# A change to a kernel

A Trainium2 kernel in Tile for eight cores. Each change is traced through the code before it is run; then its result is given, and at the end why.

## The reference

~~~python
import jax, jax.numpy as jnp
from jax import lax
import numpy as np
D_MODEL = 1024
BATCH = 1
SEQ = 1024
DEPTH = 1
CONV_DIM = D_MODEL
CONV_KERNEL = 31
POOL_DIM = D_MODEL
POOL_WINDOWS = (2, 4, 8, 16)
N_POOL_GROUPS = len(POOL_WINDOWS)
POOL_GROUP_DIM = POOL_DIM // N_POOL_GROUPS
POOL_OUT_GROUP_DIM = D_MODEL // N_POOL_GROUPS
D_FF = 2816
FFN_KERNEL = 3
IN_COLS = 2 * CONV_DIM + POOL_DIM + 2 * D_MODEL
EPS = 1e-6
kernel_name = "hybrid_gated_conformer_pool_block"
def rmsnorm(x, g):
    xf = x.astype(jnp.float32)
    y = xf * lax.rsqrt(jnp.mean(xf * xf, axis=-1, keepdims=True) + EPS)
    return (y * g.astype(jnp.float32)).astype(x.dtype)
def layernorm(x, g, b):
    xf = x.astype(jnp.float32)
    mu = jnp.mean(xf, axis=-1, keepdims=True)
    var = jnp.mean(jnp.square(xf - mu), axis=-1, keepdims=True)
    y = (xf - mu) * lax.rsqrt(var + EPS)
    return (y * g.astype(jnp.float32) + b.astype(jnp.float32)).astype(x.dtype)
def causal_dwconv(x, w, b):
    k, c = w.shape
    xp = jnp.pad(x, ((0, 0), (k - 1, 0), (0, 0)))
    y = lax.conv_general_dilated(
        xp, w[:, None, :].astype(x.dtype), window_strides=(1,), padding="VALID",
        dimension_numbers=("NWC", "WIO", "NWC"), feature_group_count=c)
    return y + b
def conformer_conv_branch(val, gate, dw_w, dw_b, ln_g, ln_b, w_out):
    u = val * jax.nn.sigmoid(gate)
    u = causal_dwconv(u, dw_w, dw_b)
    u = layernorm(u, ln_g, ln_b)
    u = jax.nn.silu(u)
    return jnp.einsum("bsc,cd->bsd", u, w_out)
def pool_branch(u, w_groups, scale):
    b, s, _ = u.shape
    uf = u.astype(jnp.float32).reshape(b, s, N_POOL_GROUPS, POOL_GROUP_DIM)
    cs = jnp.cumsum(uf, axis=1)
    pos1 = jnp.arange(1, s + 1, dtype=jnp.float32)[None, :, None]
    outs = []
    for g, w in enumerate(POOL_WINDOWS):
        c = cs[:, :, g]
        lag = jnp.pad(c[:, : s - w], ((0, 0), (w, 0), (0, 0)))
        cnt = jnp.minimum(pos1, float(w))
        outs.append((c - lag) / cnt - uf[:, :, g])
    pooled = jnp.stack(outs, axis=2).astype(u.dtype)
    y = jnp.einsum("bsgc,gcd->bsgd", pooled, w_groups).reshape(b, s, D_MODEL)
    return y * scale
def gdfn(h, w_up, dw_w, dw_b, w_down):
    u = jnp.einsum("bsd,df->bsf", h, w_up)
    u = causal_dwconv(u, dw_w, dw_b)
    a, g = jnp.split(u, 2, axis=-1)
    return jnp.einsum("bsf,fd->bsd", jax.nn.gelu(a) * g, w_down)
def setup_float32(seed: int = 0) -> dict:
    key = jax.random.key(0)
    ks = jax.random.split(key, 20)
    f32 = jnp.float32
    nrm = lambda k, shape: jax.random.normal(k, shape, f32)
    L, D = DEPTH, D_MODEL
    return {
        "x": nrm(ks[0], (BATCH, SEQ, D)),
        "w_in": nrm(ks[1], (L, D, IN_COLS)) * D ** -0.5,
        "b_in": nrm(ks[2], (L, IN_COLS)) * 0.02,
        "conv_dw_w": nrm(ks[3], (L, CONV_KERNEL, CONV_DIM)) * CONV_KERNEL ** -0.5,
        "conv_dw_b": nrm(ks[4], (L, CONV_DIM)) * 0.02,
        "conv_ln_g": 1.0 + 0.05 * nrm(ks[5], (L, CONV_DIM)),
        "conv_ln_b": 0.02 * nrm(ks[6], (L, CONV_DIM)),
        "conv_w_out": nrm(ks[7], (L, CONV_DIM, D)) * CONV_DIM ** -0.5,
        "pool_w": nrm(ks[8], (L, N_POOL_GROUPS, POOL_GROUP_DIM, POOL_OUT_GROUP_DIM)) * POOL_GROUP_DIM ** -0.5,
        "pool_scale": 1.0 + 0.05 * nrm(ks[9], (L, D)),
        "mix_w_out": nrm(ks[10], (L, D, D)) * D ** -0.5,
        "norm_mix": 1.0 + 0.05 * nrm(ks[11], (L, D)),
        "ffn_w_up": nrm(ks[12], (L, D, 2 * D_FF)) * D ** -0.5,
        "ffn_dw_w": nrm(ks[13], (L, FFN_KERNEL, 2 * D_FF)) * FFN_KERNEL ** -0.5,
        "ffn_dw_b": nrm(ks[14], (L, 2 * D_FF)) * 0.02,
        "ffn_w_down": nrm(ks[15], (L, D_FF, D)) * D_FF ** -0.5,
        "norm_ffn": 1.0 + 0.05 * nrm(ks[16], (L, D)),
        "norm_final": 1.0 + 0.05 * nrm(ks[17], (D,)),
    }
def reference_float32(x, w_in, b_in, conv_dw_w, conv_dw_b, conv_ln_g, conv_ln_b, conv_w_out,
              pool_w, pool_scale, mix_w_out, norm_mix, ffn_w_up, ffn_dw_w, ffn_dw_b,
              ffn_w_down, norm_ffn, norm_final):
    c0 = CONV_DIM
    c1 = 2 * CONV_DIM
    c2 = c1 + POOL_DIM
    c3 = c2 + D_MODEL
    for l in range(DEPTH):
        h = rmsnorm(x, norm_mix[l])
        proj = jnp.einsum("bsd,dc->bsc", h, w_in[l]) + b_in[l]
        conv_val, conv_gate = proj[..., :c0], proj[..., c0:c1]
        pool_in = proj[..., c1:c2]
        gate_a = jax.nn.sigmoid(proj[..., c2:c3])
        gate_b = jax.nn.sigmoid(proj[..., c3:])
        ya = conformer_conv_branch(conv_val, conv_gate, conv_dw_w[l], conv_dw_b[l],
                                   conv_ln_g[l], conv_ln_b[l], conv_w_out[l])
        yb = pool_branch(pool_in, pool_w[l], pool_scale[l])
        merged = gate_a * ya + gate_b * yb
        x = x + jnp.einsum("bsd,de->bse", merged, mix_w_out[l])
        h = rmsnorm(x, norm_ffn[l])
        x = x + gdfn(h, ffn_w_up[l], ffn_dw_w[l], ffn_dw_b[l], ffn_w_down[l])
    return rmsnorm(x, norm_final)
_drawn_inputs = setup_float32
def setup_float32(seed=0):
    import zlib
    import numpy as np
    out = dict(_drawn_inputs(seed))
    spreads = {}
    factors = {'b_in': 6.445,
     'conv_dw_b': 4.413,
     'conv_ln_g': 2.858,
     'conv_ln_b': 8.0,
     'ffn_dw_b': 4.066,
     'pool_scale': 3.492,
     'norm_ffn': 2.711}
    for name, (base, spread) in spreads.items():
        noise = np.random.default_rng([zlib.crc32(name.encode()), seed]).standard_normal(out[name].shape)
        drawn = base * np.exp(spread * noise) if base else spread * noise
        out[name] = __import__('jax').numpy.asarray(drawn.astype(out[name].dtype))
    for name, factor in factors.items():
        out[name] = (out[name] * factor).astype(out[name].dtype)
    return out
def setup_inputs():
    return {k: jnp.asarray(v).astype(jnp.bfloat16) for k, v in setup_float32(0).items()}
def reference(**inputs):
    out = reference_float32(**{k: v.astype(jnp.float32) for k, v in inputs.items()})
    return jax.tree.map(lambda v: v.astype(jnp.bfloat16), out)
~~~

## The kernel

This version passes the check below.

~~~python
import concourse.bass as bass
from concourse import mybir
BF = mybir.dt.bfloat16
F32 = mybir.dt.float32
ACT = mybir.ActivationFunctionType
ALU = mybir.AluOpType
ENG = mybir.EngineType
GROUPS = [list(range(8))]
EPS = 1e-6
T = 1024
D = 1024
KW = 31
NS = 36
FS = 352
FB = [(0, 128), (128, 128), (256, 96)]
MESH = ("core_a", "core_b", "hbm")
def input_shard_spec():
    return {
        "x": (None, MESH, None),
        "conv_dw_w": (None, None, MESH),
        "conv_dw_b": (None, MESH),
        "ffn_w_down": (None, MESH, None),
    }
def kernel(tc, ins, outs):
    with (
        tc.sbuf_pool(name="sb", bufs=1) as sb,
        tc.sbuf_pool(name="wk", bufs=2) as wk,
        tc.psum_pool(name="ps", bufs=8) as psp,
        tc.manual_schedule(),
    ):
        _body(tc, tc.nc, ins, outs[0], ins["x"][0], sb, wk, psp)
def _body(tc, nc, ins, out, x, sb, wk, psp):
    def bank(shape, name, dt=F32):
        return psp.tile(shape, dt, tag="ps", name=name)
    epsx = sb.tile([128, 2], F32, name="epsx")
    nc.vector.memset(epsx[:, 0:1], D * EPS)
    nc.vector.memset(epsx[:, 1:2], EPS)
    dum = sb.tile([128, 8], F32, name="dum")
    def preload(func, col, src=None):
        src = epsx[:, 0:1] if src is None else src
        p = src.shape[0]
        nc.scalar.activation(dum[0:p, col:col + 1], src, func, scale=0.0, bias=epsx[0:p, 0:1])
    xo = sb.tile([128, D], BF, name="xo")
    nc.sync.dma_start(out=xo[:], in_=x[:, :])
    va0 = sb.tile([8, 128], BF, name="va0")
    nc.scalar.dma_start(out=va0[:], in_=ins["norm_mix"][0].rearrange("(k p) -> k p", p=128))
    cw = sb.tile([KW, 128], BF, name="cw")
    nc.scalar.dma_start(out=cw[:], in_=ins["conv_dw_w"][0])
    preload(ACT.Sqrt, 0)
    pid_s = nc.sync.partition_id()
    w_in = ins["w_in"][0].rearrange("(k p) n -> p k n", p=128)
    w_own = [sb.tile([128, 8, 128], BF, name=f"wown{j}") for j in range(3)]
    def load_w(j):
        nc.sync.dma_start(out=w_own[j][:], in_=w_in[:, :, bass.ds(pid_s * 128 + j * 1024, 128)])
    load_w(1)
    load_w(0)
    va1 = sb.tile([6, 128], BF, name="va1")
    b3 = ins["b_in"][0, 0:3072].rearrange("(j r p) -> j r p", r=8, p=128)
    b2 = ins["b_in"][0, 3072:5120].rearrange("(r j p) -> r j p", r=8, p=128)
    nc.sync.dma_start(out=va1[0:3, :], in_=b3[:, bass.ds(pid_s, 1), :].rearrange("j o p -> (j o) p"))
    nc.sync.dma_start(out=va1[3:5, :], in_=b2[bass.ds(pid_s, 1), :, :].rearrange("o j p -> (o j) p"))
    nc.sync.dma_start(out=va1[5:6, :], in_=ins["conv_dw_b"][:])
    load_w(2)
    ident = sb.tile([128, 128], BF, name="ident")
    nc.gpsimd.memset(ident[:], 0.0)
    nc.gpsimd.affine_select(
        out=ident[:], in_=ident[:], compare_op=ALU.not_equal, fill=1.0, base=0,
        pattern=[[-1, 128]], channel_multiplier=1,
    )
    ident32 = sb.tile([128, 128], BF, name="ident32")
    nc.vector.tensor_scalar_mul(ident32[:], ident[:], 32.0)
    identf = sb.tile([128, 128], F32, name="identf")
    nc.vector.tensor_copy(identf[:], ident[:])
    onesm = sb.tile([128, 128], BF, name="onesm")
    nc.vector.memset(onesm[:], 1.0 / 1024.0)
    onesf = sb.tile([128, 128], F32, name="onesf")
    nc.vector.memset(onesf[:], 1.0)
    nhalf = sb.tile([128, 2], F32, name="nhalf")
    nc.vector.memset(nhalf[:], -0.5)
    hT = [sb.tile([128, 8, 2, 128], BF, name=f"hT{q}", tag=f"hT{q}") for q in range(4)]
    u_ph = sb.tile([128, 4, 256], BF, name="u_ph")
    u4 = sb.tile([128, 4, 264], BF, name="u4")
    nc.vector.memset(u4[:, :, 0:8], 0.0)
    snd_p = sb.tile([128, 8, 144], BF, name="snd_p")
    snd_u = sb.tile([128, 8, 128], BF, name="snd_u")
    snd_g = sb.tile([128, 8, 2, 128], BF, name="snd_g")
    rcv_p = sb.tile([128, 8, 144], BF, name="rcv_p")
    rcv_u = sb.tile([128, 8, 128], BF, name="rcv_u")
    rcv_g = sb.tile([128, 8, 2, 128], BF, name="rcv_g")
    nc.vector.memset(snd_p[:, 0, 0:16], 0.0)
    et = sb.tile([128, 4, NS, 32], BF, name="et", tag="et")
    va_t = sb.tile([128, 8], F32, name="va_t")
    va_b = sb.tile([128, 6], F32, name="va_b")
    def to_columns(dst, src, n):
        pt = bank([128, 64], "ps_t", BF)
        nc.tensor.transpose(pt[:, 0:n], src[0:n, :], ident[0:n, 0:n])
        nc.vector.tensor_copy(dst[:, 0:n], pt[:, 0:n])
    def norm_send(cc, src, ssum, gcol, hs, dst, sems, nm):
        sr = sb.tile([128, 2], F32, name=f"sr{nm}")
        nc.scalar.activation(sr[:, 0:1], ssum, ACT.Sqrt, bias=epsx[:, 0:1])
        nc.vector.reciprocal(sr[:, 1:2], sr[:, 0:1])
        dt = sb.tile([128, 128], BF, name=f"diag{nm}")
        nc.vector.tensor_scalar_mul(dt[:], ident32[:], sr[:, 1:2])
        pss = []
        for q in range(4):
            ps = bank([128, 2, 128], "ps_x")
            for kk in range(2):
                k = 2 * q + kk
                nc.tensor.matmul(
                    ps[:, kk, :], lhsT=src[:, 128 * k:128 * k + 128], rhs=dt[:], start=True, stop=True
                )
            pss.append(ps)
        for q in range(4):
            nc.vector.tensor_scalar_mul(hs[q][:, 0, :], pss[q][:, 0, :], gcol(2 * q))
            nc.scalar.activation(hs[q][:, 1, :], pss[q][:, 1, :], ACT.Copy, scale=gcol(2 * q + 1))
            cc.remote_dma_broadcast_einops(
                dst[q][:], hs[q][:], remote_sem=sems[q], repeat="R p k t -> S p R k t"
            )
        for q in range(4):
            cc.wait_inc(sems[q], 16, acquire=[dst[q][:]])
    def rhs_h(k, h):
        return hT[k // 2][:, 4 * h:4 * h + 4, k % 2, :]
    def proj(lhs, h, name):
        ps = bank([128, 512], name)
        for k in range(8):
            nc.tensor.matmul(ps[:], lhsT=lhs(k), rhs=rhs_h(k, h), start=(k == 0), stop=(k == 7))
        return ps
    def uout(h, pg, pv):
        sg = wk.tile([128, 512], BF, name="sg", tag="sg")
        nc.scalar.activation(sg[:], pg[:], ACT.Sigmoid, bias=va_b[:, 1:2])
        nc.vector.scalar_tensor_tensor(
            out=u_ph[:, :, 128 * h:128 * h + 128].rearrange("p q m -> p m q"),
            in0=pv[:].rearrange("p (m q) -> p m q", q=4), scalar=va_b[:, 0:1],
            in1=sg[:].rearrange("p (m q) -> p m q", q=4), op0=ALU.add, op1=ALU.mult,
        )
    def build_taps():
        cwr = sb.tile([KW, 4, 4, 32], BF, name="cwr")
        nc.vector.tensor_copy(
            cwr[:], cw[:].rearrange("k (g c) -> k g c", g=4).unsqueeze(2).to_broadcast([KW, 4, 4, 32])
        )
        rev = sb.tile([KW, 39], BF, name="rev")
        nc.gpsimd.memset(rev[:], 0.0)
        nc.gpsimd.affine_select(
            out=rev[:], in_=rev[:], compare_op=ALU.not_equal, fill=1.0, base=-33,
            pattern=[[1, 39]], channel_multiplier=1,
        )
        mk = sb.tile([128, 32], BF, name="mk")
        nc.gpsimd.tensor_tensor(mk[:], ident[:, 0:32], ident[:, 32:64], ALU.add)
        nc.gpsimd.tensor_tensor(mk[:], mk[:], ident[:, 64:96], ALU.add)
        nc.gpsimd.tensor_tensor(mk[:], mk[:], ident[:, 96:128], ALU.add)
        ps = bank([128, 4, 39], "ps_w")
        for g in range(4):
            nc.tensor.matmul(
                ps[:, g, :], lhsT=cwr[:, g, :, :].rearrange("k q c -> k (q c)"), rhs=rev[:],
                start=True, stop=True,
            )
        wt = sb.tile([128, 4, NS], F32, name="wt")
        for q in range(4):
            sl = slice(32 * q, 32 * q + 32)
            nc.vector.tensor_copy(wt[sl, :, :], ps[sl, :, 3 - q:39 - q])
        for g in range(4):
            nc.gpsimd.tensor_tensor(
                et[:, g, :, :], mk[:].unsqueeze(1).to_broadcast([128, NS, 32]),
                wt[:, g, :].unsqueeze(2).to_broadcast([128, NS, 32]), ALU.mult,
            )
        return mk
    def shuffle_in(h):
        ps = bank([128, 4, 128], "ps_si")
        for g in range(4):
            for q in range(4):
                nc.tensor.matmul(
                    ps[32 * q:32 * q + 32, g, :], lhsT=ident[:, 32 * g:32 * g + 32],
                    rhs=u_ph[:, q, 128 * h:128 * h + 128], start=True, stop=True, skip_group_check=True,
                )
        nc.vector.tensor_copy(u4[:, 0:2, 8 + 128 * h:136 + 128 * h], ps[:, 0:2, :])
        nc.scalar.copy(u4[:, 2:4, 8 + 128 * h:136 + 128 * h], ps[:, 2:4, :])
    def conv(h):
        ps = bank([128, 4, 128], "ps_c")
        for g in range(4):
            for j in range(9):
                nc.tensor.matmul(
                    ps[:, g, :], lhsT=et[:, g, 4 * j:4 * j + 4, :].rearrange("p s c -> p (s c)"),
                    rhs=u4[:, g, 8 + 128 * h - j:136 + 128 * h - j], start=(j == 0), stop=(j == 8),
                )
        y4 = wk.tile([128, 4, 128], BF, name="y4", tag="y4")
        nc.vector.tensor_copy(y4[:, 0:2, :], ps[:, 0:2, :])
        nc.scalar.copy(y4[:, 2:4, :], ps[:, 2:4, :])
        return y4
    def shuffle_out(h, y4):
        ps = bank([128, 4, 128], "ps_so")
        for p in range(4):
            for g in range(4):
                nc.tensor.matmul(
                    ps[32 * g:32 * g + 32, p, :], lhsT=ident[:, 32 * p:32 * p + 32],
                    rhs=y4[:, g, :], start=True, stop=True, skip_group_check=True,
                )
        nc.vector.tensor_scalar_add(
            snd_u[:, 4 * h:4 * h + 4, :].rearrange("c s (m p) -> c (s m) p", p=4),
            ps[:].rearrange("c p m -> c m p"), va_b[:, 5:6],
        )
    def pool_corr():
        corr = sb.tile([128, 8, 4, 16], F32, name="corr")
        io = sb.tile([128, 16], F32, name="io")
        nc.gpsimd.iota(io[:], pattern=[[1, 16]], base=1, channel_multiplier=0, allow_small_or_imprecise_dtypes=True)
        nc.gpsimd.memset(corr[:], 1.0)
        for g in range(4):
            w = float(2 << g)
            nc.vector.tensor_scalar(corr[:, 0, g, :], io[:], w, 1.0 / w, op0=ALU.min, op1=ALU.mult)
            nc.vector.reciprocal(corr[:, 0, g, :], corr[:, 0, g, :])
        pid_v = nc.vector.partition_id()
        cor = sb.tile([128, 4, 16], F32, name="cor")
        nc.vector.tensor_copy(cor[:], corr[:, bass.ds(pid_v, 1), :, :].rearrange("p o g t -> p (o g) t"))
        return cor
    def pool_sums():
        sums = []
        prev = rcv_p
        for g in range(4):
            sh = 1 << g
            n = 8 - 2 * g
            lo = 2 * sh - 1
            cur = sb.tile([128, n, 144], F32, name=f"sum{g}", tag=f"sum{g}")
            off = 0 if g == 0 else 2
            nc.gpsimd.tensor_tensor(
                cur[:, :, lo:144], prev[:, off:off + n, lo:144], prev[:, off:off + n, lo - sh:144 - sh], ALU.add
            )
            sums.append(cur)
            prev = cur
        return sums
    def pool_fix(sums):
        for g in range(4):
            nc.gpsimd.tensor_tensor(
                sums[g][:, 0:2, 16:32], sums[g][:, 0:2, 16:32],
                cor[:, g, :].unsqueeze(1).to_broadcast([128, 2, 16]), ALU.mult
            )
    def pool_out(g):
        nc.vector.scalar_tensor_tensor(
            out=pooled[:, 2 * g:2 * g + 2, :], in0=sums[g][:, 0:2, 16:144], scalar=1.0 / (2 << g),
            in1=rcv_p[:, 2 * g:2 * g + 2, 16:144], op0=ALU.mult, op1=ALU.subtract,
        )
    with tc.collective(
        replica_groups=GROUPS, shared_outs=[t[:] for t in hT] + [rcv_p[:], rcv_u[:], rcv_g[:]], sems=7
    ) as cc:
        to_columns(va_t, va0, 8)
        ss = sb.tile([128, 1], F32, name="ss")
        junk = wk.tile([128, D], BF, name="junk", tag="junk")
        nc.scalar.activation(junk[:], xo[:], ACT.Square, accum_out=ss[:])
        hs0 = [sb.tile([128, 2, 128], BF, name=f"hsa{q}", tag=f"hs{q}") for q in range(4)]
        norm_send(cc, xo, ss[:], lambda k: va_t[:, k:k + 1], hs0, hT, cc.sems[0:4], "a")
        to_columns(va_b, va1, 6)
        mk = build_taps()
        cor = pool_corr()
        preload(ACT.Sigmoid, 1, hs0[3][:, 1, 0:1])
        pgv = [[bank([128, 512], "ps_gv") for h in range(2)] for j in range(2)]
        for k in range(8):
            for j in (1, 0):
                for h in range(2):
                    nc.tensor.matmul(
                        pgv[j][h][:], lhsT=w_own[j][:, k, :], rhs=rhs_h(k, h), start=(k == 0), stop=(k == 7)
                    )
        vb = sb.tile([24, 128], BF, name="vb")
        w_gab = sb.tile([128, 8, 256], BF, name="w_gab")
        w_p = sb.tile([128, 4, 2, 256], BF, name="w_p")
        ps_b = sb.tile([128, D], BF, name="ps_b")
        w_u = sb.tile([128, 8, 2, FS], BF, name="w_u")
        w_d = sb.tile([128, 3, D], BF, name="w_d")
        vf = sb.tile([4, 2, FS], BF, name="vf")
        gfr = sb.tile([128, 256], BF, name="gfr")
        nc.vector.tensor_copy(w_gab[0:1, 0, 0:1], hT[3][0:1, 7, 1, 0:1])
        nc.sync.dma_start(out=w_gab[:], in_=w_in[:, :, bass.ds(pid_s * 256 + 3072, 256)])
        for i, n in enumerate(("conv_ln_g", "conv_ln_b", "norm_ffn")):
            nc.sync.dma_start(out=vb[8 * i:8 * i + 8, :], in_=ins[n][0].rearrange("(k p) -> k p", p=128))
        def load_full(t, name, parts):
            v = ins[name][0].rearrange("(k p) n -> p k n", p=128)
            n = 8 // parts
            for h in range(parts):
                nc.sync.dma_start(out=t[:, n * h:n * h + n, :], in_=v[:, n * h:n * h + n, :])
        nc.sync.dma_start(out=w_p[:], in_=ins["pool_w"][0].rearrange("g (k p) n -> p g k n", p=128))
        nc.sync.dma_start(out=ps_b[:], in_=ins["pool_scale"][0:1, :].to_broadcast([128, D]))
        w_o = sb.tile([128, 8, D], BF, name="w_o", tag="w_o")
        load_full(w_o, "conv_w_out", 4)
        w_m = sb.tile([128, 8, D], BF, name="w_m", tag="w_m")
        for j in range(2):
            nc.sync.dma_start(out=vf[0:3, j, :], in_=ins["ffn_dw_w"][0, :, bass.ds(pid_s * FS + 2816 * j, FS)])
            nc.sync.dma_start(out=vf[3:4, j, :], in_=ins["ffn_dw_b"][:, bass.ds(pid_s * FS + 2816 * j, FS)])
        for e in range(4):
            nc.sync.dma_start(
                out=gfr[32 * e:32 * e + 32, :],
                in_=ins["norm_final"][256 * e:256 * e + 256].unsqueeze(0).to_broadcast([32, 256]),
            )
        def load_ffn():
            up_v = ins["ffn_w_up"][0].rearrange("(k p) n -> p k n", p=128)
            for k in range(0, 8, 2):
                for j in range(2):
                    nc.sync.dma_start(
                        out=w_u[:, k:k + 2, j, :], in_=up_v[:, k:k + 2, bass.ds(pid_s * FS + 2816 * j, FS)]
                    )
            wd_v = ins["ffn_w_down"][0]
            nc.sync.dma_start(out=w_d[:, 0:2, :], in_=wd_v[0:256, :].rearrange("(k p) n -> p k n", p=128))
            nc.sync.dma_start(out=w_d[0:96, 2, :], in_=wd_v[256:352, :])
        for h in range(2):
            uout(h, pgv[1][h], pgv[0][h])
        pp0 = proj(lambda k: w_own[2][:, k, :], 0, "ps_p")
        shuffle_in(0)
        nc.scalar.activation(
            snd_p[:, 0:4, 16:144], pp0[:].rearrange("p (s t) -> p s t", s=4), ACT.Identity, bias=va_b[:, 2:3]
        )
        pp1 = proj(lambda k: w_own[2][:, k, :], 1, "ps_p")
        shuffle_in(1)
        nc.scalar.activation(
            snd_p[:, 4:8, 16:144], pp1[:].rearrange("p (s t) -> p s t", s=4), ACT.Identity, bias=va_b[:, 2:3]
        )
        nc.vector.tensor_copy(snd_p[:, 1:8, 0:16], snd_p[:, 0:7, 128:144])
        cc.remote_dma_broadcast_einops(
            rcv_p[:], snd_p[:], remote_sem=cc.sems[4], rearrange="R p S f -> S p R f"
        )
        cc.wait_inc(cc.sems[4], 16, acquire=[rcv_p[:]])
        y0 = conv(0)
        nc.gpsimd.tensor_copy(w_m[0:1, 0, 0:1], rcv_p[0:1, 0, 0:1])
        load_full(w_m, "mix_w_out", 4)
        sums = pool_sums()
        y1 = conv(1)
        def gab(j, h):
            ps = proj(lambda k: w_gab[:, k, 128 * j:128 * j + 128], h, "ps_g")
            nc.scalar.activation(
                snd_g[:, 4 * h:4 * h + 4, j, :], ps[:].rearrange("p (s t) -> p s t", s=4),
                ACT.Sigmoid, bias=va_b[:, 3 + j:4 + j],
            )
        shuffle_out(0, y0)
        shuffle_out(1, y1)
        cc.remote_dma_broadcast_einops(
            rcv_u[:], snd_u[:], remote_sem=cc.sems[5], rearrange="R p S f -> S p R f"
        )
        cc.wait_inc(cc.sems[5], 16, acquire=[rcv_u[:]])
        gab(0, 0)
        nc.vector.tensor_tensor(
            w_p[:], w_p[:],
            ps_b[:].rearrange("p (g n) -> p g n", g=4).unsqueeze(2).to_broadcast([128, 4, 2, 256]), ALU.mult,
        )
        pool_fix(sums)
        vb_t = sb.tile([128, 24], F32, name="vb_t")
        to_columns(vb_t, vb, 24)
        vb_c = sb.tile([128, 24], BF, name="vb_c")
        nc.vector.tensor_copy(vb_c[:], vb_t[:])
        gab(0, 1)
        sq = sb.tile([128, 8, 128], BF, name="sq", tag="sq")
        nc.vector.tensor_tensor(sq[:], rcv_u[:], rcv_u[:], ALU.mult)
        pmean = bank([128, 128], "ps_s")
        pst = bank([128, 2], "ps_s")
        for k in range(8):
            nc.tensor.matmul(
                pst[:, 0:1], lhsT=rcv_u[:, k, :], rhs=onesm[:, 0:1], start=(k == 0), stop=(k == 7)
            )
        for k in range(8):
            nc.tensor.matmul(pmean[:], lhsT=onesm[:], rhs=rcv_u[:, k, :], start=(k == 0), stop=(k == 7))
        for k in range(8):
            nc.tensor.matmul(pst[:, 1:2], lhsT=sq[:, k, :], rhs=onesm[:, 0:1], start=(k == 0), stop=(k == 7))
        st = sb.tile([128, 6], F32, name="st")
        nc.vector.tensor_copy(st[:, 0:2], pst[:])
        nc.vector.tensor_tensor(st[:, 2:3], st[:, 0:1], st[:, 0:1], ALU.mult)
        nc.vector.tensor_tensor(st[:, 3:4], st[:, 1:2], st[:, 2:3], ALU.subtract)
        nc.vector.tensor_scalar(st[:, 3:4], st[:, 3:4], 0.0, EPS, op0=ALU.max, op1=ALU.add)
        nc.gpsimd.tensor_tensor(st[:, 4:5], st[:, 3:4], nhalf[:, 0:1], ALU.pow)
        cen = sb.tile([128, 8, 128], F32, name="cen", tag="f4")
        nc.vector.tensor_tensor(
            cen[:], rcv_u[:], pmean[:].unsqueeze(1).to_broadcast([128, 8, 128]), ALU.subtract
        )
        dln = sb.tile([128, 128], F32, name="dln")
        nc.vector.tensor_scalar_mul(dln[:], identf[:], st[:, 4:5])
        nc.vector.tensor_tensor(
            cen[:], cen[:], vb_c[:, 0:8].unsqueeze(2).to_broadcast([128, 8, 128]), ALU.mult
        )
        gab(1, 0)
        pln = bank([128, 128], "ps_l")
        nc.tensor.matmul(pln[:], lhsT=onesf[:], rhs=dln[:], start=True, stop=True)
        gab(1, 1)
        cc.remote_dma_broadcast_einops(
            rcv_g[:], snd_g[:], remote_sem=cc.sems[6], rearrange="R p S j f -> S p R j f"
        )
        cc.wait_inc(cc.sems[6], 16, acquire=[rcv_g[:]])
    z = sb.tile([128, 8, 128], BF, name="z")
    sz = sb.tile([128, 8, 128], BF, name="sz", tag="sz")
    for h in range(2):
        c = slice(4 * h, 4 * h + 4)
        nc.vector.tensor_tensor(
            z[:, c, :], cen[:, c, :], pln[:].unsqueeze(1).to_broadcast([128, 4, 128]), ALU.mult
        )
        nc.vector.tensor_tensor(
            z[:, c, :], z[:, c, :], vb_c[:, 8 + 4 * h:12 + 4 * h].unsqueeze(2).to_broadcast([128, 4, 128]), ALU.add
        )
        nc.scalar.activation(sz[:, c, :], z[:, c, :], ACT.Sigmoid)
    pooled = sb.tile([128, 8, 128], BF, name="pooled")
    pool_out(0)
    pool_out(1)
    for h in range(2):
        c = slice(4 * h, 4 * h + 4)
        nc.vector.tensor_tensor(z[:, c, :], z[:, c, :], sz[:, c, :], ALU.mult)
    pool_out(2)
    pool_out(3)
    nc.vector.tensor_copy(w_u[0:1, 0, 0, 0:1], rcv_g[0:1, 0, 0, 0:1])
    load_ffn()
    pm = [bank([128, 512], "ps_m") for _ in range(2)]
    for e in range(2):
        nc.tensor.matmul(
            pm[e][:], lhsT=ident[:], rhs=xo[:, 512 * e:512 * e + 512], start=True, stop=False, skip_group_check=True
        )
    gv = rcv_g[:].rearrange("p r j t -> p (r j) t")
    mg = sb.tile([128, 8, 128], BF, name="mg")
    def conv_out(q):
        pa = bank([128, 4, 128], "ps_a")
        for oo in range(4):
            o = 4 * q + oo
            for k in range(8):
                nc.tensor.matmul(
                    pa[:, oo, :], lhsT=w_o[:, k, 128 * o:128 * o + 128], rhs=z[:, k, :],
                    start=(k == 0), stop=(k == 7),
                )
        t1 = wk.tile([128, 4, 128], BF, name="t1", tag="t1")
        nc.vector.tensor_tensor(t1[:], pa[:], gv[:, 4 * q:4 * q + 4, :], ALU.mult)
        return t1
    def pool_mm(q):
        pb = bank([128, 4, 128], "ps_b")
        for oo in range(4):
            o = 4 * q + oo
            g = o // 2
            for k in range(2):
                nc.tensor.matmul(
                    pb[:, oo, :], lhsT=w_p[:, g, k, 128 * (o % 2):128 * (o % 2) + 128],
                    rhs=pooled[:, 2 * g + k, :], start=(k == 0), stop=(k == 1),
                )
        t2 = wk.tile([128, 4, 128], BF, name="t2", tag="t2")
        nc.vector.tensor_tensor(t2[:], pb[:], gv[:, 8 + 4 * q:12 + 4 * q, :], ALU.mult)
        return t2
    t1a = conv_out(0)
    t2a, t2b = pool_mm(0), pool_mm(1)
    nc.vector.tensor_tensor(mg[:, 0:4, :], t1a[:], t2a[:], ALU.add)
    t1b = conv_out(1)
    nc.vector.tensor_tensor(mg[:, 4:8, :], t1b[:], t2b[:], ALU.add)
    preload(ACT.Sqrt, 2, sz[:, 7, 0:1])
    for kh in range(2):
        for e in range(2):
            for k in range(4 * kh, 4 * kh + 4):
                nc.tensor.matmul(
                    pm[e][:], lhsT=mg[:, k, :], rhs=w_m[:, k, 512 * e:512 * e + 512],
                    start=False, stop=(k == 7), skip_group_check=True,
                )
    pt = bank([128, 6, 4], "ps_t", BF)
    vf_t = sb.tile([128, 6, 4], F32, name="vf_t")
    for f in range(3):
        f0, fm = FB[f]
        for j in range(2):
            nc.tensor.transpose(pt[0:fm, 2 * f + j, :], vf[:, j, f0:f0 + fm], ident[0:4, 0:4])
    nc.vector.tensor_copy(vf_t[:, 0:4, :], pt[:, 0:4, :])
    nc.vector.tensor_copy(vf_t[0:96, 4:6, :], pt[0:96, 4:6, :])
    x1 = sb.tile([128, D], F32, name="x1", tag="f4")
    x1r = sb.tile([128, 4, 256], F32, name="x1r")
    x1b = sb.tile([128, D], BF, name="x1b")
    s2 = sb.tile([128, 4], F32, name="s2")
    for e in range(2):
        junk = wk.tile([128, D], BF, name="junk2", tag="junk")
        nc.scalar.activation(junk[:, 0:512], pm[e][:], ACT.Square, accum_out=s2[:, e:e + 1])
        nc.vector.tensor_copy(x1b[:, 512 * e:512 * e + 512], pm[e][:])
    nc.vector.tensor_tensor(s2[:, 2:3], s2[:, 0:1], s2[:, 1:2], ALU.add)
    hg = [sb.tile([128, 8, 2, 128], BF, name=f"hg{q}", tag=f"xg{q}") for q in range(4)]
    hs1 = [sb.tile([128, 2, 128], BF, name=f"hsb{q}", tag=f"hs{q}") for q in range(4)]
    with tc.collective(replica_groups=GROUPS, shared_outs=[t[:] for t in hg], sems=4) as cc:
        norm_send(cc, x1b, s2[:, 2:3], lambda k: vb_t[:, 16 + k:17 + k], hs1, hg, cc.sems, "b")
    preload(ACT.Gelu_apprx_tanh, 3, hs1[3][:, 1, 0:1])
    for e in range(2):
        if e == 0:
            nc.vector.tensor_copy(x1[:, 0:512], pm[0][:])
        else:
            nc.scalar.copy(x1[:, 512:1024], pm[1][:])
    for e in range(4):
        for q in range(4):
            nc.sync.dma_start(
                out=x1r[32 * e:32 * e + 32, q, :], in_=x1[32 * q:32 * q + 32, 256 * e:256 * e + 256]
            )
    act = sb.tile([128, 3, 8, 8, 16], BF, name="act", tag="et")
    ub6 = sb.tile([128, 6, 2 + T], BF, name="ub6", tag="w_o")
    ub = [[ub6[:, 3 * j + f, :] for f in range(3)] for j in range(2)]
    for j in range(2):
        for f in range(3):
            nc.gpsimd.memset(ub[j][f][:, 0:2], 0.0)
    def up_mm(ps, j, f, h, k):
        f0, fm = FB[f]
        nc.tensor.matmul(
            ps[0:fm, :], lhsT=w_u[:, k, j, f0:f0 + fm], rhs=hg[k // 2][:, 4 * h:4 * h + 4, k % 2, :],
            start=(k == 0), stop=(k == 7),
        )
    def conv3(ps, j, f, h):
        fm = FB[f][1]
        t0 = 512 * h
        col = lambda q: vf_t[0:fm, 2 * f + j, q:q + 1]
        b = ub[j][f]
        nc.scalar.copy(b[0:fm, 2 + t0:514 + t0], ps[0:fm, :])
        y = wk.tile([128, 512], F32, name="y", tag="y", bufs=3)
        nc.scalar.activation(y[0:fm, :], ps[0:fm, :], ACT.Identity, scale=col(2), bias=col(3))
        nc.vector.scalar_tensor_tensor(
            out=y[0:fm, :], in0=b[0:fm, 1 + t0:513 + t0], scalar=col(1), in1=y[0:fm, :],
            op0=ALU.mult, op1=ALU.add,
        )
        yb = wk.tile([128, 512], BF, name="yb", tag="yb", bufs=4)
        nc.vector.scalar_tensor_tensor(
            out=yb[0:fm, :], in0=b[0:fm, t0:512 + t0], scalar=col(0), in1=y[0:fm, :],
            op0=ALU.mult, op1=ALU.add,
        )
        return yb
    order = [(j, f, h) for f in range(3) for h in range(2) for j in range(2)]
    first = order[:4]
    done = {}
    pss = {g: bank([128, 512], "ps_u") for g in first}
    for k in range(8):
        for g in first:
            up_mm(pss[g], *g, k)
    def finish(f, h):
        fm = FB[f][1]
        ya, yg = done[(0, f, h)], done[(1, f, h)]
        ge = wk.tile([128, 512], BF, name="ge", tag="ge")
        nc.scalar.activation(ge[0:fm, :], ya[0:fm, :], ACT.Gelu_apprx_tanh)
        nc.vector.tensor_tensor(
            act[0:fm, f, :, 4 * h:4 * h + 4, :].rearrange("p m s i -> p s m i"),
            ge[0:fm, :].rearrange("p (s m i) -> p s m i", s=4, i=16),
            yg[0:fm, :].rearrange("p (s m i) -> p s m i", s=4, i=16), ALU.mult,
        )
    late = None
    for g in order:
        if g not in pss:
            pss[g] = bank([128, 512], "ps_u")
            for k in range(8):
                up_mm(pss[g], *g, k)
        done[g] = conv3(pss[g], *g)
        if g[0] == 0 and late is not None:
            finish(*late)
        if g[0] == 1:
            late = g[1:]
    finish(*late)
    preload(ACT.Sqrt, 4, act[0:96, 2, 7, 7, 0:1])
    sel = sb.tile([128, 48], BF, name="sel")
    nc.gpsimd.memset(sel[:], 0.0)
    blk = sb.tile([128, 4, 32], F32, name="blk")
    mk32 = sb.tile([128, 32], F32, name="mk32")
    nc.vector.tensor_copy(mk32[:], mk[:])
    nc.vector.tensor_copy(blk[:], mk32[:].unsqueeze(1).to_broadcast([128, 4, 32]))
    nc.vector.tensor_tensor(sel[:, 16:32], mk[:, 0:16], mk[:, 16:32], ALU.add)
    got = [sb.tile([128, 2, D], BF, name=f"got{m}", tag=f"xg{m}") for m in range(4)]
    fin = sb.tile([128, 4, 8, 256], BF, name="fin", tag="w_m")
    s3 = sb.tile([128, 4, 4], F32, name="s3")
    out_v = out[0].rearrange("(R q r) (e f) -> q e r R f", q=4, r=32, e=4)
    part = [sb.tile([128, 2, D], BF, name=f"part{m}", tag=f"hT{m}") for m in range(4)]
    with tc.collective(
        replica_groups=GROUPS, shared_outs=[g[:] for g in got] + [fin[:]], sems=8
    ) as cc:
        pd = {}
        def down(m, e, fs):
            if (m, e) not in pd:
                pd[m, e] = bank([128, 512], "ps_d")
            for f in fs:
                fm = FB[f][1]
                nc.tensor.matmul(
                    pd[m, e][:], lhsT=act[0:fm, f, m, :, :].rearrange("p s i -> p (s i)"),
                    rhs=w_d[0:fm, f, 512 * e:512 * e + 512], start=(f == 0), stop=(f == 2),
                )
        def push(m):
            q = m // 2
            nc.vector.tensor_copy(part[q][:, m % 2, 0:512], pd[m, 0][:])
            nc.scalar.copy(part[q][:, m % 2, 512:1024], pd[m, 1][:])
            cc.remote_dma_broadcast_einops(
                got[q][:, m % 2, :], part[q][:, m % 2, :], remote_sem=cc.sems[q],
                rearrange="R (S j) e -> S (R j) e",
            )
            if m % 2 == 1:
                cc.wait_inc(cc.sems[q], 32, acquire=[got[q][:]])
        def last(q):
            pz = bank([128, 256], "ps_z")
            for e in range(4):
                sl = slice(32 * e, 32 * e + 32)
                c = slice(256 * e, 256 * e + 256)
                nc.tensor.matmul(
                    pz[sl, :], lhsT=sel[:, 16:48], rhs=got[q][:, 0, c], start=True, stop=False,
                    skip_group_check=True,
                )
                nc.tensor.matmul(
                    pz[sl, :], lhsT=sel[:, 0:32], rhs=got[q][:, 1, c], start=False, stop=True,
                    skip_group_check=True,
                )
            x2 = wk.tile([128, 256], F32, name="x2", tag="x2")
            nc.vector.tensor_tensor(x2[:], pz[:], x1r[:, q, :], ALU.add)
            junk = wk.tile([128, 256], BF, name="junk3", tag="junk3")
            nc.scalar.activation(junk[:], x2[:], ACT.Square, accum_out=s3[:, q, 0:1])
            pn = bank([128, 1], "ps_n")
            nc.tensor.matmul(
                pn[:], lhsT=blk[:].rearrange("p a b -> p (a b)"), rhs=s3[:, q, 0:1], start=True, stop=True
            )
            nc.scalar.activation(s3[:, q, 1:2], pn[:], ACT.Sqrt, scale=1.0 / D, bias=epsx[:, 1:2])
            nc.vector.reciprocal(s3[:, q, 2:3], s3[:, q, 1:2])
            yo = wk.tile([128, 256], BF, name="yo", tag="yo")
            nc.vector.scalar_tensor_tensor(
                out=yo[:], in0=x2[:], scalar=s3[:, q, 2:3], in1=gfr[:], op0=ALU.mult, op1=ALU.mult
            )
            cc.remote_dma_broadcast_einops(
                fin[:, q, :, :], yo[:], remote_sem=cc.sems[4 + q], repeat="R p e -> S p R e"
            )
            cc.wait_inc(cc.sems[4 + q], 16, acquire=[fin[:, q, :, :]])
            for e in range(4):
                nc.sync.dma_start(out=out_v[q, e], in_=fin[32 * e:32 * e + 32, q, :, :])
        for m in range(3):
            for e in range(2):
                down(m, e, (0, 1))
        for m in range(8):
            for e in range(2):
                down(m, e, (0, 1, 2) if m >= 3 else (2,))
            push(m)
            if m >= 4 and m % 2 == 0:
                last(m // 2 - 2)
        last(2)
        last(3)
~~~

## The check

Each version is built for the chip and then run in the instruction-level simulator with its race detector on. The run must end, and the outputs must be finite and agree with the reference within bounds. A version can fail by a data race, a semaphore race, a deadlock, NaN or inf, wrong values, a read of memory that it has not written, or a refusal by the build. The simulator fills memory that was never written with NaN and refuses most reads of bytes that still belong to an earlier tile. Tile gives a tile its slot at its first write; tiles of one tag take their slots in the order in which the code first writes them, while other ready work may be reordered; a deadlock over slots is found when the kernel is built.

## Change 1, to the kernel above

~~~diff
--- before.py
+++ after.py
@@ -60,7 +60,6 @@
     nc.sync.dma_start(out=va1[0:3, :], in_=b3[:, bass.ds(pid_s, 1), :].rearrange("j o p -> (j o) p"))
     nc.sync.dma_start(out=va1[3:5, :], in_=b2[bass.ds(pid_s, 1), :, :].rearrange("o j p -> (o j) p"))
     nc.sync.dma_start(out=va1[5:6, :], in_=ins["conv_dw_b"][:])
-    load_w(2)
     ident = sb.tile([128, 128], BF, name="ident")
     nc.gpsimd.memset(ident[:], 0.0)
     nc.gpsimd.affine_select(
@@ -77,6 +76,17 @@
     nc.vector.memset(onesf[:], 1.0)
     nhalf = sb.tile([128, 2], F32, name="nhalf")
     nc.vector.memset(nhalf[:], -0.5)
+    corr = sb.tile([128, 8, 4, 16], F32, name="corr")
+    io = sb.tile([128, 16], F32, name="io")
+    nc.gpsimd.iota(io[:], pattern=[[1, 16]], base=1, channel_multiplier=0, allow_small_or_imprecise_dtypes=True)
+    nc.vector.memset(corr[:], 1.0)
+    for g in range(4):
+        w = float(2 << g)
+        nc.vector.tensor_scalar(corr[:, 0, g, :], io[:], w, 1.0 / w, op0=ALU.min, op1=ALU.mult)
+    nc.vector.reciprocal(corr[:, 0, :, :], corr[:, 0, :, :])
+    pid_v = nc.vector.partition_id()
+    cor = sb.tile([128, 4, 16], F32, name="cor")
+    nc.vector.tensor_copy(cor[:], corr[:, bass.ds(pid_v, 1), :, :].rearrange("p o g t -> p (o g) t"))
     hT = [sb.tile([128, 8, 2, 128], BF, name=f"hT{q}", tag=f"hT{q}") for q in range(4)]
     u_ph = sb.tile([128, 4, 256], BF, name="u_ph")
     u4 = sb.tile([128, 4, 264], BF, name="u4")
@@ -95,9 +105,9 @@
         pt = bank([128, 64], "ps_t", BF)
         nc.tensor.transpose(pt[:, 0:n], src[0:n, :], ident[0:n, 0:n])
         nc.vector.tensor_copy(dst[:, 0:n], pt[:, 0:n])
-    def norm_send(cc, src, ssum, gcol, hs, dst, sems, nm):
+    def norm_send(cc, src, ssum, rest, gcol, hs, dst, sems, nm):
         sr = sb.tile([128, 2], F32, name=f"sr{nm}")
-        nc.scalar.activation(sr[:, 0:1], ssum, ACT.Sqrt, bias=epsx[:, 0:1])
+        nc.scalar.activation(sr[:, 0:1], ssum, ACT.Sqrt, bias=rest)
         nc.vector.reciprocal(sr[:, 1:2], sr[:, 0:1])
         dt = sb.tile([128, 128], BF, name=f"diag{nm}")
         nc.vector.tensor_scalar_mul(dt[:], ident32[:], sr[:, 1:2])
@@ -198,35 +208,19 @@
             snd_u[:, 4 * h:4 * h + 4, :].rearrange("c s (m p) -> c (s m) p", p=4),
             ps[:].rearrange("c p m -> c m p"), va_b[:, 5:6],
         )
-    def pool_corr():
-        corr = sb.tile([128, 8, 4, 16], F32, name="corr")
-        io = sb.tile([128, 16], F32, name="io")
-        nc.gpsimd.iota(io[:], pattern=[[1, 16]], base=1, channel_multiplier=0, allow_small_or_imprecise_dtypes=True)
-        nc.gpsimd.memset(corr[:], 1.0)
-        for g in range(4):
-            w = float(2 << g)
-            nc.vector.tensor_scalar(corr[:, 0, g, :], io[:], w, 1.0 / w, op0=ALU.min, op1=ALU.mult)
-            nc.vector.reciprocal(corr[:, 0, g, :], corr[:, 0, g, :])
-        pid_v = nc.vector.partition_id()
-        cor = sb.tile([128, 4, 16], F32, name="cor")
-        nc.vector.tensor_copy(cor[:], corr[:, bass.ds(pid_v, 1), :, :].rearrange("p o g t -> p (o g) t"))
-        return cor
-    def pool_sums():
-        sums = []
-        prev = rcv_p
-        for g in range(4):
-            sh = 1 << g
-            n = 8 - 2 * g
-            lo = 2 * sh - 1
-            cur = sb.tile([128, n, 144], F32, name=f"sum{g}", tag=f"sum{g}")
-            off = 0 if g == 0 else 2
-            nc.gpsimd.tensor_tensor(
-                cur[:, :, lo:144], prev[:, off:off + n, lo:144], prev[:, off:off + n, lo - sh:144 - sh], ALU.add
-            )
-            sums.append(cur)
-            prev = cur
-        return sums
-    def pool_fix(sums):
+    sums = []
+    def pool_sum(g):
+        prev = sums[g - 1] if g else rcv_p
+        sh = 1 << g
+        n = 8 - 2 * g
+        lo = 2 * sh - 1
+        cur = sb.tile([128, n, 144], F32, name=f"sum{g}", tag=f"sum{g}")
+        off = 0 if g == 0 else 2
+        nc.gpsimd.tensor_tensor(
+            cur[:, :, lo:144], prev[:, off:off + n, lo:144], prev[:, off:off + n, lo - sh:144 - sh], ALU.add
+        )
+        sums.append(cur)
+    def pool_fix():
         for g in range(4):
             nc.gpsimd.tensor_tensor(
                 sums[g][:, 0:2, 16:32], sums[g][:, 0:2, 16:32],
@@ -245,10 +239,9 @@
         junk = wk.tile([128, D], BF, name="junk", tag="junk")
         nc.scalar.activation(junk[:], xo[:], ACT.Square, accum_out=ss[:])
         hs0 = [sb.tile([128, 2, 128], BF, name=f"hsa{q}", tag=f"hs{q}") for q in range(4)]
-        norm_send(cc, xo, ss[:], lambda k: va_t[:, k:k + 1], hs0, hT, cc.sems[0:4], "a")
+        norm_send(cc, xo, ss[:], epsx[:, 0:1], lambda k: va_t[:, k:k + 1], hs0, hT, cc.sems[0:4], "a")
         to_columns(va_b, va1, 6)
         mk = build_taps()
-        cor = pool_corr()
         preload(ACT.Sigmoid, 1, hs0[3][:, 1, 0:1])
         pgv = [[bank([128, 512], "ps_gv") for h in range(2)] for j in range(2)]
         for k in range(8):
@@ -265,20 +258,22 @@
         w_d = sb.tile([128, 3, D], BF, name="w_d")
         vf = sb.tile([4, 2, FS], BF, name="vf")
         gfr = sb.tile([128, 256], BF, name="gfr")
-        nc.vector.tensor_copy(w_gab[0:1, 0, 0:1], hT[3][0:1, 7, 1, 0:1])
+        nc.vector.tensor_copy(w_own[2][0:1, 0, 0:1], hT[3][0:1, 7, 1, 0:1])
+        load_w(2)
         nc.sync.dma_start(out=w_gab[:], in_=w_in[:, :, bass.ds(pid_s * 256 + 3072, 256)])
         for i, n in enumerate(("conv_ln_g", "conv_ln_b", "norm_ffn")):
             nc.sync.dma_start(out=vb[8 * i:8 * i + 8, :], in_=ins[n][0].rearrange("(k p) -> k p", p=128))
-        def load_full(t, name, parts):
+        def load_full(t, name, parts, which):
             v = ins[name][0].rearrange("(k p) n -> p k n", p=128)
             n = 8 // parts
-            for h in range(parts):
+            for h in which:
                 nc.sync.dma_start(out=t[:, n * h:n * h + n, :], in_=v[:, n * h:n * h + n, :])
         nc.sync.dma_start(out=w_p[:], in_=ins["pool_w"][0].rearrange("g (k p) n -> p g k n", p=128))
         nc.sync.dma_start(out=ps_b[:], in_=ins["pool_scale"][0:1, :].to_broadcast([128, D]))
         w_o = sb.tile([128, 8, D], BF, name="w_o", tag="w_o")
-        load_full(w_o, "conv_w_out", 4)
+        load_full(w_o, "conv_w_out", 4, range(4))
         w_m = sb.tile([128, 8, D], BF, name="w_m", tag="w_m")
+        load_full(w_m, "mix_w_out", 4, (0, 1))
         for j in range(2):
             nc.sync.dma_start(out=vf[0:3, j, :], in_=ins["ffn_dw_w"][0, :, bass.ds(pid_s * FS + 2816 * j, FS)])
             nc.sync.dma_start(out=vf[3:4, j, :], in_=ins["ffn_dw_b"][:, bass.ds(pid_s * FS + 2816 * j, FS)])
@@ -315,9 +310,6 @@
         )
         cc.wait_inc(cc.sems[4], 16, acquire=[rcv_p[:]])
         y0 = conv(0)
-        nc.gpsimd.tensor_copy(w_m[0:1, 0, 0:1], rcv_p[0:1, 0, 0:1])
-        load_full(w_m, "mix_w_out", 4)
-        sums = pool_sums()
         y1 = conv(1)
         def gab(j, h):
             ps = proj(lambda k: w_gab[:, k, 128 * j:128 * j + 128], h, "ps_g")
@@ -331,19 +323,30 @@
             rcv_u[:], snd_u[:], remote_sem=cc.sems[5], rearrange="R p S f -> S p R f"
         )
         cc.wait_inc(cc.sems[5], 16, acquire=[rcv_u[:]])
+        pool_sum(0)
+        pool_sum(1)
         gab(0, 0)
         nc.vector.tensor_tensor(
             w_p[:], w_p[:],
             ps_b[:].rearrange("p (g n) -> p g n", g=4).unsqueeze(2).to_broadcast([128, 4, 2, 256]), ALU.mult,
         )
-        pool_fix(sums)
         vb_t = sb.tile([128, 24], F32, name="vb_t")
         to_columns(vb_t, vb, 24)
         vb_c = sb.tile([128, 24], BF, name="vb_c")
         nc.vector.tensor_copy(vb_c[:], vb_t[:])
         gab(0, 1)
+        pt = bank([128, 6, 4], "ps_t", BF)
+        vf_t = sb.tile([128, 6, 4], F32, name="vf_t")
+        for f in range(3):
+            f0, fm = FB[f]
+            for j in range(2):
+                nc.tensor.transpose(pt[0:fm, 2 * f + j, :], vf[:, j, f0:f0 + fm], ident[0:4, 0:4])
+        nc.vector.tensor_copy(vf_t[:, 0:4, :], pt[:, 0:4, :])
+        nc.vector.tensor_copy(vf_t[0:96, 4:6, :], pt[0:96, 4:6, :])
         sq = sb.tile([128, 8, 128], BF, name="sq", tag="sq")
         nc.vector.tensor_tensor(sq[:], rcv_u[:], rcv_u[:], ALU.mult)
+        nc.vector.tensor_copy(w_m[0:1, 4, 0:1], rcv_u[0:1, 0, 0:1])
+        load_full(w_m, "mix_w_out", 4, (2, 3))
         pmean = bank([128, 128], "ps_s")
         pst = bank([128, 2], "ps_s")
         for k in range(8):
@@ -360,7 +363,10 @@
         nc.vector.tensor_tensor(st[:, 3:4], st[:, 1:2], st[:, 2:3], ALU.subtract)
         nc.vector.tensor_scalar(st[:, 3:4], st[:, 3:4], 0.0, EPS, op0=ALU.max, op1=ALU.add)
         nc.gpsimd.tensor_tensor(st[:, 4:5], st[:, 3:4], nhalf[:, 0:1], ALU.pow)
-        cen = sb.tile([128, 8, 128], F32, name="cen", tag="f4")
+        pool_sum(2)
+        pool_sum(3)
+        pool_fix()
+        cen = sb.tile([128, 8, 128], BF, name="cen")
         nc.vector.tensor_tensor(
             cen[:], rcv_u[:], pmean[:].unsqueeze(1).to_broadcast([128, 8, 128]), ALU.subtract
         )
@@ -388,14 +394,12 @@
             z[:, c, :], z[:, c, :], vb_c[:, 8 + 4 * h:12 + 4 * h].unsqueeze(2).to_broadcast([128, 4, 128]), ALU.add
         )
         nc.scalar.activation(sz[:, c, :], z[:, c, :], ACT.Sigmoid)
-    pooled = sb.tile([128, 8, 128], BF, name="pooled")
-    pool_out(0)
-    pool_out(1)
     for h in range(2):
         c = slice(4 * h, 4 * h + 4)
         nc.vector.tensor_tensor(z[:, c, :], z[:, c, :], sz[:, c, :], ALU.mult)
-    pool_out(2)
-    pool_out(3)
+    pooled = sb.tile([128, 8, 128], BF, name="pooled")
+    for g in range(4):
+        pool_out(g)
     nc.vector.tensor_copy(w_u[0:1, 0, 0, 0:1], rcv_g[0:1, 0, 0, 0:1])
     load_ffn()
     pm = [bank([128, 512], "ps_m") for _ in range(2)]
@@ -405,17 +409,18 @@
         )
     gv = rcv_g[:].rearrange("p r j t -> p (r j) t")
     mg = sb.tile([128, 8, 128], BF, name="mg")
-    def conv_out(q):
-        pa = bank([128, 4, 128], "ps_a")
+    pa = [bank([128, 4, 128], "ps_a") for _ in range(2)]
+    def conv_out(q, kh):
         for oo in range(4):
             o = 4 * q + oo
-            for k in range(8):
-                nc.tensor.matmul(
-                    pa[:, oo, :], lhsT=w_o[:, k, 128 * o:128 * o + 128], rhs=z[:, k, :],
-                    start=(k == 0), stop=(k == 7),
-                )
+            for k in range(4 * kh, 4 * kh + 4):
+                nc.tensor.matmul(
+                    pa[q][:, oo, :], lhsT=w_o[:, k, 128 * o:128 * o + 128], rhs=z[:, k, :],
+                    start=(k == 0), stop=(k == 7), skip_group_check=True,
+                )
+    def gate_a(q):
         t1 = wk.tile([128, 4, 128], BF, name="t1", tag="t1")
-        nc.vector.tensor_tensor(t1[:], pa[:], gv[:, 4 * q:4 * q + 4, :], ALU.mult)
+        nc.vector.tensor_tensor(t1[:], pa[q][:], gv[:, 4 * q:4 * q + 4, :], ALU.mult)
         return t1
     def pool_mm(q):
         pb = bank([128, 4, 128], "ps_b")
@@ -430,10 +435,14 @@
         t2 = wk.tile([128, 4, 128], BF, name="t2", tag="t2")
         nc.vector.tensor_tensor(t2[:], pb[:], gv[:, 8 + 4 * q:12 + 4 * q, :], ALU.mult)
         return t2
-    t1a = conv_out(0)
+    conv_out(0, 0)
+    conv_out(1, 0)
+    conv_out(0, 1)
+    t1a = gate_a(0)
     t2a, t2b = pool_mm(0), pool_mm(1)
     nc.vector.tensor_tensor(mg[:, 0:4, :], t1a[:], t2a[:], ALU.add)
-    t1b = conv_out(1)
+    conv_out(1, 1)
+    t1b = gate_a(1)
     nc.vector.tensor_tensor(mg[:, 4:8, :], t1b[:], t2b[:], ALU.add)
     preload(ACT.Sqrt, 2, sz[:, 7, 0:1])
     for kh in range(2):
@@ -443,14 +452,6 @@
                     pm[e][:], lhsT=mg[:, k, :], rhs=w_m[:, k, 512 * e:512 * e + 512],
                     start=False, stop=(k == 7), skip_group_check=True,
                 )
-    pt = bank([128, 6, 4], "ps_t", BF)
-    vf_t = sb.tile([128, 6, 4], F32, name="vf_t")
-    for f in range(3):
-        f0, fm = FB[f]
-        for j in range(2):
-            nc.tensor.transpose(pt[0:fm, 2 * f + j, :], vf[:, j, f0:f0 + fm], ident[0:4, 0:4])
-    nc.vector.tensor_copy(vf_t[:, 0:4, :], pt[:, 0:4, :])
-    nc.vector.tensor_copy(vf_t[0:96, 4:6, :], pt[0:96, 4:6, :])
     x1 = sb.tile([128, D], F32, name="x1", tag="f4")
     x1r = sb.tile([128, 4, 256], F32, name="x1r")
     x1b = sb.tile([128, D], BF, name="x1b")
@@ -459,11 +460,12 @@
         junk = wk.tile([128, D], BF, name="junk2", tag="junk")
         nc.scalar.activation(junk[:, 0:512], pm[e][:], ACT.Square, accum_out=s2[:, e:e + 1])
         nc.vector.tensor_copy(x1b[:, 512 * e:512 * e + 512], pm[e][:])
-    nc.vector.tensor_tensor(s2[:, 2:3], s2[:, 0:1], s2[:, 1:2], ALU.add)
+        if e == 0:
+            nc.vector.tensor_scalar_add(s2[:, 2:3], s2[:, 0:1], D * EPS)
     hg = [sb.tile([128, 8, 2, 128], BF, name=f"hg{q}", tag=f"xg{q}") for q in range(4)]
     hs1 = [sb.tile([128, 2, 128], BF, name=f"hsb{q}", tag=f"hs{q}") for q in range(4)]
     with tc.collective(replica_groups=GROUPS, shared_outs=[t[:] for t in hg], sems=4) as cc:
-        norm_send(cc, x1b, s2[:, 2:3], lambda k: vb_t[:, 16 + k:17 + k], hs1, hg, cc.sems, "b")
+        norm_send(cc, x1b, s2[:, 1:2], s2[:, 2:3], lambda k: vb_t[:, 16 + k:17 + k], hs1, hg, cc.sems, "b")
     preload(ACT.Gelu_apprx_tanh, 3, hs1[3][:, 1, 0:1])
     for e in range(2):
         if e == 0:
~~~

### Trace

**Step 1. The hunks in order.**
- `load_w(2)` moves from the prologue to after the first `hT` wait, behind a Vector touch of `w_own[2]`.
- `corr`, `io` and `cor` move to the prologue. The `corr` memset goes from GpSimd to Vector, and one reciprocal replaces four.
- `norm_send` gains `rest` as the Sqrt bias.
- `pool_sums` becomes `pool_sum(g)` over a shared list, and its calls move later.
- The touch of `w_gab` disappears.
- `load_full` takes `which`. `w_m` chunks 0 and 1 load early, and chunks 2 and 3 load after a touch that reads `rcv_u`.
- The `vf` transposes and `vf_t` move into the first collective.
- `cen` becomes BF with its own tag.
- The `pool_out` calls are grouped.
- `conv_out(q)` becomes `conv_out(q, kh)` over two `pa` banks, with `skip_group_check=True`, plus `gate_a`.
- `s2[:, 2:3]` now holds the first half sum plus `D * EPS`.

**Step 2. Late `load_w(2)`.** Does `proj(lambda k: w_own[2][:, k, :], ...)` read bytes nobody wrote? The touch writes `w_own[2][0:1, 0, 0:1]`, then the DMA writes the whole tile. Both come earlier in code than `pp0`. Tile generates semaphores for the write-after-write and for the read. The touch reads `hT[3][0:1, 7, 1, 0:1]`, which is acquired by `cc.wait_inc(sems[q], 16, acquire=[dst[q][:]])` for q=3. Removing the `w_gab` touch leaves the `w_gab` DMA as its first writer, which needs no source on chip. Closed.

**Step 3. `corr` and `cor`.** Rows 1 to 7 are 1.0 from the memset. For g=0, row 0 is min(t,2)/2, giving 0.5 and then 1. For g=3 it is min(t,16)/16. The single reciprocal over `corr[:, 0, :, :]` covers all four g after all four writes. `io` is fp32 from iota, written before its reads. `pool_fix` reads `cor` through the enclosing scope, where it is now bound earlier. Vector memset and reciprocal on SBUF are ordinary operands. Closed.

**Step 4. `rest`.** For call "a" the bias is `epsx[:, 0:1]`, as before. For call "b" the input is `s2[:, 1:2]` and the bias is `s2[:, 2:3]` = `s2[:, 0:1]` + D·EPS, so the Sqrt argument is sum0 + sum1 + D·EPS. Does the e=0 add precede its source? The Square with `accum_out=s2[:, 0:1]` is written first in that same trip. Both operands are [128,1] fp32 in SBUF. The value agrees with the old form.

**Step 5. Pool sums.** Order: `pool_sum(0)` reads `rcv_p` from column 0 and writes columns 1..143. g=1 writes 3..143 from `sums[0]` blocks 2..7, reading columns 3..143 and 1..141. g=3 has n=2, lo=15, and reads columns 15..143 and 7..135 of `sums[2]`, whose first written column is 7. No unwritten column is read. `rcv_p` was acquired at `cc.wait_inc(cc.sems[4], 16, ...)`. `pool_fix` comes after g=3, and every `pool_out` comes after that. Closed.

**Step 6. `w_m`.** With parts=4, n=2, so `(0, 1)` fills k 0..3 and `(2, 3)` fills 4..7. The touch at `w_m[0:1, 4, 0:1]` lies in chunk 2, which is overwritten later. All eight k are present before the `pm` matmuls. The later tile `fin` shares the tag "w_m" but is first written far later. Closed.

**Step 7. `vf_t`.** The four DMAs into `vf` are written in code before the transposes. The PSUM writes are bf16 runs of four elements starting at multiples of 8 bytes, so each pair fills an aligned word. For f=2 only 96 rows are written and only `pt[0:96, 4:6, :]` is read. The first read of `vf_t` is in `conv3`, much later.

**Step 8. Space.** `cen` adds 2048 bytes. Summing per partition, with each tile rounded to 32 bytes: the `sb` tiles come to 179008 and `wk` to 28672, together 207680. The usable space is about 208 KiB, so about 5,100 bytes remain. It fits.

**Step 9. `cen` in BF.** It is written, scaled and read through `z`. The extra roundings are about 2^-9 relative each, into a bf16 `z`. `dln` and `pln` stay fp32. This is small against a bf16 output.

**Step 10. PSUM slots.** Live after `pm` are pm0, pm1, pa0, pa1, then pb0, pb1: six of eight. Earlier tiles have readers in code before `pm`; `pln` is read by the `z` multiplies. During `norm_send` "b", pm0, pm1 and four `ps_x` make six. No cycle is visible.

**Step 11. `conv_out(q, kh)`, the bits.** `bank([128, 4, 128], "ps_a")` is 512 fp32 columns, 2 KiB, so all four oo share one bank. M=128, so every matmul writes all four quadrants. Here is q=0 by hand.

`conv_out(0, 0)`:
- oo=0, k=0 has `start=True`. It clears the bank's bits, writes columns 0..127 and sets their bits. k=1..3 accumulate.
- oo=1, k=0 has `start=True`. According to the Trainium skill's PSUM page, `first_mm` clears bits over the whole 2 KiB bank on the quadrants written, not only its own columns. The bits of columns 0..127 are now clear, while the data stay.
- oo=2, k=0 clears columns 128..255 likewise. oo=3, k=0 clears 256..383. On exit only columns 384..511 have bits set.

`conv_out(1, 0)` does the same in the other bank and does not touch bank 0.

`conv_out(0, 1)`:
- oo=0, k=4 has `start=False`. Is the bit set? No later write has set it, so the matmul overwrites and the partial sum of k=0..3 is lost. k=5..7 add.
- oo=1 and oo=2 lose their first halves likewise.
- oo=3, k=4 finds its bits set and accumulates all eight k correctly.

So o=0, 1, 2 hold only the sum over k=4..7, and o=3 is right. For q=1, o=4, 5, 6 lose the same half.

**Step 12. Does anything rescue the sums?** The older form ran k=0..7 for one oo before the next start, so no open group was cut. Nothing in the diff zeroes the bank or limits `start` to the first oo. `skip_group_check=True` is on these matmuls, so a check on groups would not stand in the way. The PE keeps matmuls in program order, so the outcome is the same on every schedule. All lost data are overwritten by finite values, so no NaN follows.

**Step 13. Size.** `gate_a` multiplies the truncated `pa`, and `mg` carries it into `pm`, x1, both norms and the output. Six of eight 128-channel blocks of `ya` lose half of 1024 input channels. With `conv_ln_g` scaled by 2.858 the branch is not minor, so the error is far above rounding.

**Step 14. Weighing.** The moved loads, sums, transposes and bias close. One fault remains, certain on every schedule: interleaved accumulation groups in one bank, each with its own `start`. The run should finish with finite outputs that disagree with the reference, so the forecast is wrong values.

Verdict before the run: it gives wrong values (chance of passing: 3 in 100).

### Result

The version gave wrong values.

~~~text
AssertionError: relative error 3.994514e-01 > 2e-2
assert 0.3994514332125826 < 0.02
~~~

## Trying a fix

Step 11 found it: in each `pa` bank, the `start=(k == 0)` of `oo` 1, 2 and 3 clears the bits of still-open groups, and the `kh` = 1 pass overwrites them. That fits relative error 3.994514e-01 against 2e-2. The repair needs one bank clear, issued first.

~~~diff
--- before.py
+++ after.py
@@ -417,5 +417,5 @@
                 nc.tensor.matmul(
                     pa[q][:, oo, :], lhsT=w_o[:, k, 128 * o:128 * o + 128], rhs=z[:, k, :],
-                    start=(k == 0), stop=(k == 7), skip_group_check=True,
+                    start=(k == 0 and oo == 0), stop=(k == 7), skip_group_check=True,
                 )
     def gate_a(q):
~~~

Only `oo` = 0, `k` = 0 now clears each `pa` bank. The first matmuls of `oo` 1 to 3 find clear bits on their disjoint columns and overwrite; all later ones add, so each output block sums eight `k`. This rests on queue order keeping the clearing matmul first. No tile or bank is added. The remaining risk is a second fault hidden by the wrong values, such as in the moved loads or the BF `cen`, and that looks small. Chance of passing: 90 in 100.

The patched version passed the check.

The pass confirms that the `start` of `oo` 1 to 3 was the fault, and that no other fault of the change fails this check. The patch cures it and gives up nothing: both `kh` passes, both `pa` banks and `gate_a` stay. It adds no wait, and no other printed place needs the same mending. The moved loads and the BF `cen` were not tested alone, and the patched version was not run on a chip.

## Why change 1 failed

The rule is on the Trainium skill's PSUM page: a first matmul clears the written bits of the whole 2 KiB bank on the quadrants it writes, and a later matmul without the flag overwrites where a bit is clear. The old `conv_out(q)` had the same `start=(k == 0)`, but k ran 0 to 7 for one oo before the next start, so no open group was cut. The page measures this on trn2 with no error raised, so a chip would give wrong numbers too.

The trace in hindsight. The forecast of wrong values was right. Step 11 decided it and holds: it ran `conv_out(0, 0)` and then `conv_out(0, 1)` by hand and tracked which columns kept their bits. Step 12 holds too: nothing in the change zeroes the bank or limits the start.

Step 12's remark that `skip_group_check=True` keeps a check on groups out of the way leans on the argument's name. The pass of the patched version settles, for this check, the doubts on space, slots, the bf16 `cen` and the moved loads.

To carry over. When a loop change leaves several accumulation groups of one PSUM bank open at once, list after each start which columns keep their written bits, since a start clears the whole bank on the quadrants written. Among open groups that share a bank and a quadrant, only the first matmul issued there may carry the start, and the groups must write disjoint columns. Groups on different quadrants may each have their own.
